# A change to a kernel

A Trainium2 kernel in Tile. Each change is traced through the code before it is run; then its result is given, and at the end why.

## The inputs

From the reference program:

~~~python
D_MODEL = 1024
BATCH = 1
SEQ = 256
DEPTH = 2
DEC_BATCH = 1
DEC_SEQ = 1024
PAST_LEN = 256
GRID_W = 64
N_EVEN = (DEPTH + 1) // 2
N_ODD = DEPTH // 2
EPS = 1e-6
ROPE_BASE = 10000.0
NEG_INF = -1e30
Q_BLOCK = 128
A_HEADS = 16
A_KV_HEADS = 4
A_HEAD_DIM = 64
A_WIDTH = A_HEADS * A_HEAD_DIM
A_KV_WIDTH = A_KV_HEADS * A_HEAD_DIM
WINDOW = 128
BLOCK = 128
B_HEADS = 4
B_HEAD_DIM = 256
B_WIDTH = B_HEADS * B_HEAD_DIM
B_CHUNK = 64
B_CONV = 3
C_HEADS = 16
C_NOPE = 64
C_ROPE = 32
C_VDIM = 64
C_Q_RANK = 384
C_KV_RANK = 256
C_WIDTH = C_HEADS * C_VDIM
AB_SIZES = [A_WIDTH, A_KV_WIDTH, A_KV_WIDTH, A_WIDTH, B_WIDTH, B_WIDTH, B_WIDTH, B_WIDTH, B_WIDTH, 4 * B_HEADS]
AB_IN = sum(AB_SIZES)
AB_SPLITS = [sum(AB_SIZES[:i + 1]) for i in range(len(AB_SIZES) - 1)]
C_SIZES = [C_Q_RANK, C_KV_RANK, C_ROPE, C_WIDTH]
C_IN = sum(C_SIZES)
C_SPLITS = [sum(C_SIZES[:i + 1]) for i in range(len(C_SIZES) - 1)]
kernel_name = "hybrid_dit_swa_mlstm_mla_step"
F32 = jnp.float32
~~~

The reference program's inputs, by name, type and shape:

~~~text
x_prompt: float32 [1, 256, 1024]
x_sample: float32 [1, 1024, 1024]
cache_a_k: float32 [1, 1, 256, 4, 64]
cache_a_v: float32 [1, 1, 256, 4, 64]
state_b_mem: float32 [1, 1, 2, 4, 256, 256]
state_b_norm: float32 [1, 1, 2, 4, 256]
state_b_max: float32 [1, 1, 2, 4]
cache_c_kv: float32 [1, 1, 256, 256]
cache_c_krope: float32 [1, 1, 256, 32]
c: float32 [1, 1024]
c_ctx: float32 [1024]
norm_g: float32 [2, 1024]
w_mod: float32 [2, 1024, 3072]
b_mod: float32 [2, 3072]
w_in_ab: float32 [1, 1024, 7696]
sink_a: float32 [1, 16]
conv_b: float32 [1, 3, 2048]
gate_bias_b: float32 [1, 16]
norm_b: float32 [1, 1024]
w_out_ab: float32 [1, 2048, 1024]
w_in_c: float32 [1, 1024, 1696]
q_norm_c: float32 [1, 384]
w_qb_c: float32 [1, 384, 1536]
kv_norm_c: float32 [1, 256]
w_kvb_c: float32 [1, 256, 2048]
w_out_c: float32 [1, 1024, 1024]
final_norm: float32 [1024]
~~~

## The kernel

This version passes the check below. Parts that the changes do not touch are left out, as marked.

~~~python
import itertools
from contextlib import ExitStack
from functools import partial
import numpy as np
import concourse.bass as bass
import concourse.tile as tile
from concourse import mybir
F32 = mybir.dt.float32
F32R = mybir.dt.float32r
BF16 = mybir.dt.bfloat16
AF = mybir.ActivationFunctionType
ALU = mybir.AluOpType
AX = mybir.AxisListType
PSUM = bass.MemoryType.PSUM
DRAM = bass.MemoryType.DRAM
D = 1024
TS = 1024
TP = 256
T = TS + TP
PAST = 256
NT = T // 128
KD = D // 128
# ... lines 23 to 25 left out
CHUNKS = [(0, 512), (512, 512), (1024, 256)]
O_QA, O_KA, O_VA, O_ZA = 0, 1024, 1280, 1536
O_QB, O_KB, O_VB, O_OB, O_ZB, O_G = 2560, 3584, 4608, 5632, 6656, 7680
def _rope_tables(n_tok, width, grid_w=64, base=10000.0):
    half = width // 4
# ... lines 31 to 46 left out
def _constants():
# ... lines 48 to 57 left out
    rst = np.ones((128, T), f32)
# ... lines 59 to 62 left out
        "k_ropea": np.concatenate([ca, sa], axis=1),
        "k_ropec": np.concatenate([cc, sc], axis=1),
        "k_rst": rst,
    }
class Kern:
    def __init__(self, tc, I, O, dbg):
# ... lines 69 to 74 stand in the diff
        else:
            f()
    def sc(self, pool, shape, dt, tag, bufs=2):
        return self.t(pool, shape, dt, *(("scr", RING) if pool is self.ring else (tag, bufs)))
    def nm(self, s):
        self.uid += 1
        return f"{s}_{self.uid}"
    def mm(self, out, lhsT, rhs, start, stop):
        return self.nc.tensor.matmul(out, lhsT, rhs, start=start, stop=stop)
    def tr(self, out, in_):
        p = in_.shape[0]
        self.nc.tensor.transpose(out, in_, self.ident[:p, :p])
    def t(self, pool, shape, dt, tag, bufs=None):
        return pool.tile(shape, dt, tag=tag, name=self.nm(tag), **({"bufs": bufs} if bufs else {}))
    def set_psum(self, **banks):
        for p in getattr(self, "psum", {}).values():
            p.release()
        self.psum = {k: self.tc.alloc_tile_pool(name=self.nm("ps" + k), bufs=n, space=PSUM, reuse_waits="tile")
                     for k, n in banks.items()}
        for p in reversed(list(self.psum)):
            self.psum[p] = self.psum.pop(p)
    def bank(self, k):
        return self.t(self.psum[k], [128, 512], F32, k)
    def ps(self):
        return self.bank("mm" if "mm" in self.psum else "S")
    def psS(self):
        return self.bank("S")
    def psT(self):
        return self.bank("T")
    def psV(self):
        return self.bank("V")
    def dma(self, out, in_):
        f = lambda a: a.bitcast(F32) if a.dtype == F32R else a
        self.nc.sync.dma_start(f(out), f(in_))
    def dma_act(self, out, in_):
        self.nc.scalar.dma_start(out, in_)
def body(tc, I, O, dbg=None, stop_at=None):
    K = Kern(tc, I, O, dbg)
    with ExitStack() as ctx:
        K.const = ctx.enter_context(tc.tile_pool(name="const", bufs=1))
        K.dram = ctx.enter_context(tc.tile_pool(name="dram", bufs=1, space=DRAM))
        K.left = lambda n: tc.alloc_tile_pool(name=n, bufs=1, side="left", reuse_waits="tile")
        K.right = lambda n: tc.alloc_tile_pool(name=n, bufs=1, side="right", reuse_waits="tile")
        K.set_psum(S=6, T=2)
# ... lines 119 to 122 left out
def pipelined(gens, ahead):
    waiting = []
    for g in gens:
        for use in g:
            waiting.append(use)
            if len(waiting) > ahead:
                waiting.pop(0)()
            yield
    for use in waiting:
        use()
class Flow:
    def __init__(self):
        self.now, self.due = 0, {}
    def later(self, f, n):
        self.due.setdefault(self.now + n, []).append(f)
    def step(self):
        for f in self.due.pop(self.now, ()):
            f()
    def drain(self):
        while self.due:
            self.now += 1
            self.step()
def setup_consts(K):
# ... lines 146 to 148 left out
    K.small = small
    K.ident = small[:, 0, :]
    K.mbf = c.tile([128, 3, 128], BF16, tag="mbf", name="mbf")
# ... lines 152 to 156 left out
    K.vpad = unit[:, 1:5].rearrange("p (a e) -> p a e", a=2)
    K.sel = [unit[:, 1:3], unit[:, 0:2]]
    K.mhalf = c.tile([128, 1], F32, tag="mhalf", name="mhalf")
# ... lines 160 to 162 left out
    K.condT = c.tile([128, 16], F32, tag="condT", name="condT")
# ... lines 164 to 169 left out
    ps = K.ps()
# ... lines 171 to 174 left out
    K.gcol = c.tile([128, 16], F32, tag="gcol", name="gcol")
    ps = K.ps()
# ... lines 177 to 180 left out
    K.bcol = sp.tile([128, 16], F32, tag="bcol", name="bcol")
    ps = K.ps()
# ... lines 183 to 185 left out
    K.modd = [K.t(K.dram, [2, 3 * D], F32, f"modd{l}") for l in range(2)]
    K.A = [None, None]
    K.Bm = [None, None]
# ... lines 189 to 199 left out
        K.A[l], K.Bm[l] = [c.tile([128, 2, 8], F32, tag=f"{n}{l}", name=f"{n}{l}") for n in "AB"]
    ps = K.ps()
# ... lines 202 to 214 left out
def mod_ab(K, l, mv):
    nc, c = K.nc, K.const
    A = c.tile([128, 2, 8], F32, tag=f"A{l}", name=f"A{l}")
    B = c.tile([128, 2, 8], F32, tag=f"B{l}", name=f"B{l}")
# ... lines 219 to 222 left out
    K.A[l], K.Bm[l] = A, B
def mod_steps(K, p, blocks, ahead, width=512):
# ... lines 225 to 227 left out
    def ask():
# ... lines 229 to 233 left out
    def total(l, f, acc):
        ps = K.ps()
# ... lines 236 to 241 left out
    for _ in range(ahead):
# ... lines 243 to 262 left out
class DenseBlock:
    def __init__(self, K, wp, cols, fn, bufs, width, src="w_in_ab"):
        self.K, self.wp, self.cols, self.fn, self.bufs, self.width = K, wp, cols, fn, bufs, width
        self.src, self.w, self.wf, self.asked = K.I[src][0], [], [], 0
    def ask(self):
        K, F, a = self.K, sum(n for _, n in self.cols), 2 * self.asked
        wf = K.t(self.wp, [128, 2, self.width], F32, "wf", 2)[:, :, 0:F]
        o = 0
        for c0, n in self.cols:
            K.dma(wf[:, :, o:o + n], self.src[a * 128:(a + 2) * 128, c0:c0 + n].rearrange("(k p) f -> p k f", p=128))
            o += n
        self.asked += 1
        self.wf.append(wf)
    def split(self):
        K, F, wf = self.K, sum(n for _, n in self.cols), self.wf.pop(0)
        for k in range(2):
            wh, wl = [K.t(self.wp, [128, self.width], F32R, n, 2 * self.bufs)[:, 0:F] for n in ("wh", "wl")]
            K.nc.scalar.copy(wh, wf[:, k])
            K.nc.gpsimd.tensor_sub(wl, wf[:, k], wh.bitcast(F32))
            self.w.append((wh, wl))
    def load(self):
        while len(self.w) < KD:
            if self.asked < KD // 2 and len(self.wf) < 2:
                self.ask()
            else:
# ... lines 288 to 294 stand in the diff
                    yield u.cost / 2
            units = units[2:]
        for u in units:
            for half in range(2):
                u.products(half)
                if half or u.cost > 1:
                    yield min(u.cost, 1)
class Unit:
    def __init__(self, K, w, fs, F, h, l, done, across):
        self.K, self.w, self.fs, self.F, self.h, self.l, self.done, self.across = K, w, fs, F, h, l, done, across
        self.n = F if across else h.shape[2]
        self.cost = 2 if self.n == 512 else 1
    def products(self, half):
        K = self.K
        if not half:
            self.ps = K.ps()
        for k in range(half * KD // 2, (half + 1) * KD // 2):
            a, b = [t[:, self.fs:self.fs + self.F] for t in self.w[k]]
            h, l = self.h[:, k, :], self.l[:, k, :]
            for i, (x, y) in enumerate(((h, a), (h, b), (l, a)) if self.across else ((a, h), (a, l), (b, h))):
                K.mm(self.ps[0:128, 0:self.n], x, y, k + i == 0, k == KD - 1 and i == 2)
# ... lines 316 to 323 left out
def weave(main, n, side, total, lag=0):
    spent = 0
    for i in range(n):
        next(main, None)
        while spent * n < (i + 1 - lag) * total:
            spent += next(side, total)
    for _ in side:
        pass
class Dense:
    def __init__(self, blocks):
        self.blocks, self.mods, self.t = blocks, iter(()), -3
    def run(self, *args):
        for _ in self.stream(*args):
            pass
    def stream(self, n, step=0):
        for _ in range(n):
            b = self.blocks.pop(0)
            b.load()
            if self.blocks:
                self.blocks[0].load()
            for cost in b.run():
                self.t += cost if step else 0
                while step and self.t >= step:
                    next(self.mods, None)
                    self.t -= step
                yield cost
    def units(self, n):
        for _ in range(n):
            b = self.blocks.pop(0)
# ... lines 353 to 358 stand in the diff
            b.when = now + 3
        elif b.wf and len(b.w) < 2 * b.bufs - KD and now >= b.when:
            b.split()
def mod_cols(K, l, sp):
    nc = K.nc
    rows = K.t(sp, [32, 128], F32, "modrow", 1)
    for a in range(2):
        K.dma(rows[a * 16:(a + 1) * 16, :], K.modd[l][a, 0:2 * D].rearrange("(k p) -> k p", p=128))
    ps = K.psT()
    K.tr(ps[:, 0:32], rows)
# ... lines 369 to 371 left out
def gate_rows(K, p, l):
    return [gate_row(K, p, l, cd, f"gate{cd}") for cd in range(2)]
def gate_row(K, p, l, cd, tag="gate"):
    t = K.t(p, [128, D], F32, tag, 1)
    K.dma(t, K.modd[l][cd:cd + 1, 2 * D:3 * D].to_broadcast([128, D]))
# ... lines 377 to 384 left out
def hT_chunk(K, l, ci, xs_tiles, tmp_pool):
# ... lines 386 to 388 left out
    A, B = K.A[l], K.Bm[l]
    for k in range(KD):
        ps = K.psT()
# ... lines 392 to 395 left out
        hh = K.hTh[ci][:, k, :]
        hl = K.hTl[ci][:, k, :]
        nc.scalar.copy(hh, t[:, 0:N])
        (nc.gpsimd if k % 3 == 2 else nc.vector).tensor_sub(hl, t[:, 0:N], hh.bitcast(F32))
def xT_tile(K, x, xT):
    for a in range(0, KD, 4):
        ps = K.psT()
        for k in range(4):
            K.tr(ps[:, k * 128:(k + 1) * 128], x[:, (a + k) * 128:(a + k + 1) * 128])
        dst, src = xT[:, a:a + 4, :], ps.rearrange("p (k t) -> p k t", k=4)
# ... lines 406 to 409 left out
def xT_mod(K, l, ci, k, t):
    nc = K.nc
    cd = 0 if ci < 2 else 1
    hh, hl = K.hTh[ci][:, k, :], K.hTl[ci][:, k, :]
# ... lines 414 to 416 left out
def norm_x(K, pool, x, bufs=5):
# ... lines 418 to 420 left out
    nc.scalar.activation(xs, x, AF.Square, accum_out=ss)
# ... lines 422 to 424 left out
def x_src(K, tt):
    if tt < 8:
        return K.I["x_sample"][0, tt * 128:(tt + 1) * 128, :]
    return K.I["x_prompt"][0, (tt - 8) * 128:(tt - 7) * 128, :]
# ... lines 429 to 432 left out
def rope(K, pool, ps, P, tok0, N, tab, rot, eng=None):
# ... lines 434 to 441 left out
def split_out(K, pool, src, P, N, scale, dh, dl, eng=None):
    nc = K.nc
    src = src[0:P, 0:N]
# ... lines 445 to 465 left out
def split_to(K, pool, src, P, N, scale, dh, dl, l=None):
    nc = K.nc
    src = src[0:P, 0:N]
# ... lines 469 to 487 left out
def silu2_out(K, pool, ps, N, dst, tag="sz_th"):
# ... lines 489 to 493 left out
def layer_ab(K):
    nc, I = K.nc, K.I
    left, right = K.left, K.right
    d = K.d = {}
    dram = lambda shape, dt, n: K.t(K.dram, shape, dt, n)
# ... lines 499 to 508 left out
    K.hTh, K.hTl = [], []
    hp = right("hT0")
    for ci, (t0, N) in enumerate(CHUNKS):
        K.hTh.append(hp.tile([128, KD, N], F32R, tag=f"hh{ci}", name=f"hTh{ci}"))
        K.hTl.append(hp.tile([128, KD, N], F32R, tag=f"hl{ci}", name=f"hTl{ci}"))
    wp = K.wp = right("w0")
# ... lines 515 to 521 left out
        nc.scalar.activation(jk, x, AF.Square, accum_out=ss)
# ... lines 523 to 527 left out
    blocks = [DenseBlock(K, wp, [(O_VA, 256), (O_G, 16)], partial(a_values, K, gt), 6, 272)]
    dense = Dense(blocks)
# ... lines 530 to 550 left out
    xs, ks = iter(range(NT)), iter(range(KD))
# ... lines 552 to 559 left out
    sp.release()
    gp = left("gates")
    tp = right("scr")
    K.ring = tp
    K.cvp = right("conv")
    for h in range(4):
        blocks += b_proj(K, wp, tp, h)
    blocks.append(DenseBlock(K, wp, [(O_KA, 256)], partial(a_keys, K), 6, 272))
    for g in range(4):
        blocks += a_proj(K, wp, g)
    mp = left("mod")
    dense.mods = mod_steps(K, mp, mods, 4)
    K.tp = gtp = left("gtmp")
    dense.run(1, 1)
    weave(gates(K, gp, gtp, gt), 5, dense.stream(1, 1), 10)
    dense.run(3, 1)
    for _ in dense.mods:
        pass
    mod_cols(K, 1, mp)
# ... lines 579 to 626 stand in the diff
    hp = K.hp1 = right("hT1")
    K.hTh, K.hTl = [], []
    for ci, (t0, N) in enumerate(CHUNKS):
        K.hTh.append(hp.tile([128, KD, N], F32R, tag=f"hh{ci}", name=f"h1Th{ci}"))
        K.hTl.append(hp.tile([128, KD, N], F32R, tag=f"hl{ci}", name=f"h1Tl{ci}"))
    wp = K.w1 = right("w1")
    sp = right("cst")
    K.cblocks = c_blocks(K)
    K.cblocks[0].load()
    xst = []
    for tt in range(NT):
        if tt in (0, 8):
            gate = gate_row(K, p, 0, tt // 8)
        y = out_tile(K, p, [(d["aT"][tt], 4, 8)], wt, gate, K.y1[tt], 4, xb=2)
        K.dma(K.y2[tt], y)
        xst.append(norm_x(K, sp, y, 4))
        ci, i = chunk_of(tt)
        if i == CHUNKS[ci][1] // 128 - 1:
            hT_chunk(K, 1, ci, xst, sp)
            xst = []
    sp.release()
# ... lines 648 to 666 stand in the diff
        a = K.t(p, [128, nk, 128], F32, "o_a", 2)[:, 0:n, :]
        o = 0
        for i in range(0, len(src), 3):
            m = src[i + 2] - src[i + 1]
            K.dma(a[:, o:o + m, :], src[i][src[i + 1]:src[i + 2]].rearrange("k p t -> p k t"))
            o += m
        ah = K.t(p, [128, nk, 128], F32R, "o_ah", 2)[:, 0:n, :]
        al = K.t(p, [128, nk, 128], F32R, "o_al", 2)[:, 0:n, :]
        nc.scalar.copy(ah, a)
        nc.vector.tensor_sub(al, a, ah.bitcast(F32))
        parts += [(ah[:, k, :], al[:, k, :]) for k in range(n)]
    last = len(parts) - 1
    for n in range(2):
        sl = slice(n * 512, (n + 1) * 512)
        ps = K.ps()
        for i, ((ah, al), (wh, wl)) in enumerate(zip(parts, wt)):
            K.mm(ps, ah, wh[:, sl], i == 0, False)
            K.mm(ps, ah, wl[:, sl], False, False)
            K.mm(ps, al, wh[:, sl], False, i == last)
        nc.vector.tensor_mul(y[:, sl], ps, gate[:, sl])
        (nc.vector if fast else nc.gpsimd).tensor_add(y[:, sl], y[:, sl], x[:, sl])
# ... lines 688 to 690 left out
def a_values(K, gt, wt):
    nc, I, d, tp = K.nc, K.I, K.d, K.tp
# ... lines 693 to 705 left out
def a_keys(K, wt):
    nc, I, d, tp = K.nc, K.I, K.d, K.tp
# ... lines 708 to 717 left out
    def out(pt, j):
        ko = K.sc(tp, [128, 512], F32, "rp_s")[:, 0:256].rearrange("p (a f) -> p a f", a=2)
        nc.vector.tensor_copy(ko, pt[:, 0:256].rearrange("p (a f) -> p a f", a=2))
        K.later(lambda: K.dma(
            K.O["new_cache_a_k"][0, 0, :, 2 * j:2 * j + 2, :].rearrange("(a p) g d -> p a (g d)", p=128), ko))
# ... lines 723 to 733 left out
    def done(j, ci, ps):
        t0, N = CHUNKS[ci]
        if ci < 2:
            K.later(partial(rope_split, K, tp, ps, t0, N, 0.125, d["kh"][j][:, t0:t0 + N], d["kl"][j][:, t0:t0 + N]))
        else:
            K.later(partial(prompt, ps, j))
        if ci == 1:
            K.later(partial(cached, j))
    return [unit_T(K, wt, j * 128, ci, partial(done, j, ci)) for j in range(2) for ci in range(3)]
def a_sinks(K, ap):
    nc = K.nc
    K.sink = ap.tile([128, 16], F32, tag="sink", name="sink")
    K.dma(K.sink, K.I["sink_a"].to_broadcast([128, 16]))
def a_proj(K, wp, g):
    d = K.d
    def plain(ps, N, dh, dl):
        split_to(K, K.tp, ps, 128, N, None, dh, dl, l=K.sc(K.tp, [128, 512], F32R, "so_l"))
    def q_done(ci, j, ps):
        t0, N = CHUNKS[ci]
        dst = [d[s][g][j * 128:(j + 1) * 128, t0:t0 + N] for s in ("qh", "ql")]
        K.later(partial(rope_split, K, K.tp, ps, t0, N, None, *dst) if ci < 2 else partial(plain, ps, N, *dst))
    def z_done(ci, j, ps):
        t0, N = CHUNKS[ci]
        K.later(partial(silu2_out, K, K.tp, ps, N, d["sza"][g][j * 128:(j + 1) * 128, t0:t0 + N]))
    def units(done):
# ... lines 759 to 842 stand in the diff
    K.dma(cw, I["conv_b"][0].rearrange("j (k p) -> (j k) p", p=128))
    K.cw = pp.tile([128, 3, 16], F32, tag="cw", name="cw")
    ps = K.psT()
    K.tr(ps[:, 0:48], cw)
    pv = ps[:, 0:48].rearrange("p (j k) -> p j k", j=3)
    nc.vector.tensor_scalar(K.cw[:, :, 0:8], pv[:, :, 0:8], 0.5, None, ALU.mult)
    nc.vector.tensor_scalar(K.cw[:, :, 8:16], pv[:, :, 8:16], 1.0 / 32, None, ALU.mult)
    nb = gp.tile([8, 128], F32, tag="nbr", name="nbr")
    K.dma(nb, I["norm_b"].rearrange("a (k p) -> (a k) p", p=128))
    K.nb = pp.tile([128, 8], F32, tag="nb", name="nb")
    ps = K.psT()
    K.tr(ps[:, 0:8], nb)
    nc.vector.tensor_scalar(K.nb, ps[:, 0:8], 0.5, None, ALU.mult)
    n0 = gp.tile([16, 128], F32, tag="n0r", name="n0r")
    K.dma(n0, I["state_b_norm"][0, 0].rearrange("d h (j p) -> (d h j) p", p=128))
    K.n0 = pp.tile([128, 2, 4, 2, 2], F32, tag="n0", name="n0")
    K.n1 = pp.tile([128, 2, 4, 2], F32, tag="n1", name="n1")
    nc.vector.memset(K.n0, 0.0)
    ps = K.psT()
    K.tr(ps[:, 0:16], n0)
# ... lines 863 to 879 left out
    nc.scalar.activation(e, e, AF.Exp, scale=-1.0)
# ... lines 881 to 898 left out
    for src, dst in ((GI, LI), (GF, LF)):
        yield
        for c0, n in ((0, 4), (4, 4), (8, 2)):
# ... lines 902 to 911 left out
    B = gp.tile([36, T], F32, tag="gB", name="gB")
# ... lines 913 to 918 left out
    for lo, hi, ini in ((0, TS, True), (TS, T, False)):
# ... lines 920 to 924 left out
    O = K.O["new_state_b_max"]
# ... lines 926 to 930 left out
    for X in (mp, mn, bl):
# ... lines 932 to 958 left out
    nc.scalar.activation(M, M, AF.Exp, scale=-1.0)
# ... lines 960 to 967 left out
    K.w0 = pp.tile([128, 2, 4, NT], F32, tag="w0b", name="w0b")
# ... lines 969 to 972 left out
    K.cols = []
    for nm, src in (("cv", v), ("cws", ws), ("cem", M)):
        col = pp.tile([128, NT, 36], F32, tag=nm, name=nm)
        ps = K.psT()
# ... lines 977 to 986 left out
    def taken(pre, ps, ci, qk, j):
        N = CHUNKS[ci][1]
        p = K.sc(tp, [128, 516], F32, "cpre")
        pre.append(p)
        nc.scalar.copy(p[:, 1:N + 1], ps[:, 0:N])
        if ci != 1:
            nc.vector.memset(p[:, 0:1], 0.0)
        else:
            nc.vector.tensor_copy(pre[0][:, 513:514], ps[:, 0:1])
            nc.vector.tensor_copy(p[:, 0:1], pre[0][:, 512:513])
            K.later(partial(conv, pre[0], 0, qk, j))
        if ci:
            nc.vector.memset(p[:, N + 1:N + 2], 0.0)
            K.later(partial(conv, p, ci, qk, j), 3 - ci)
    def conv(p, ci, qk, j):
        t0, N = CHUNKS[ci]
# ... lines 1003 to 1043 left out
class Visit:
# ... lines 1045 to 1050 left out
    def __init__(self, K, bp, h, st, kept, c, dr, sample, first, last, other, turn=False):
        self.K, self.bp, self.h, self.st, self.kept = K, bp, h, st, kept
        self.c, self.dr, self.sample, self.first, self.other, self.turn = c, dr, sample, first, other, turn
        self.key, self.col = (dr, sample), 32 * dr + h
        self.zero = first and not sample
        self.renew = not (sample and last)
        self.final = last and not sample
        self.keyed = self.renew if not other else not (sample and first)
    def load(self):
        K, d, h, c, dr = self.K, self.K.d, self.h, self.c, self.dr
# ... lines 1061 to 1084 left out
        K, I, h, dr = self.K, self.K.I, self.h, self.dr
# ... lines 1086 to 1093 left out
    def load_gate(self):
        if not self.other:
            self.tho = self.K.t(self.bp, [128, 256], F32, "tho", 3)
            self.K.dma(self.tho, self.part(512))
# ... lines 1098 to 1102 left out
        K, nc = self.K, self.K.nc
# ... lines 1104 to 1107 left out
    def weighted(self):
        K, nc = self.K, self.K.nc
        if not self.zero:
            self.qw = K.t(self.bp, [128, 2, 128], F32, "qw", 1)
            nc.gpsimd.tensor_mul(self.qw, self.parts()[1], self.wi.to_broadcast([128, 2, 128]))
    def parts(self):
        return [self.X[:, o:o + 256].bitcast(F32).rearrange("p (j t) -> p j t", j=2) for o in (0, 256)]
    def scores(self):
        if self.other:
            K, (kT, qT) = self.K, self.parts()
            self.S = K.psT()
            for j in range(2):
                K.tr(self.S[:, j * 128:(j + 1) * 128], kT[:, j, :])
            for j in range(2):
                K.mm(self.S[:, 256:384], kT[:, j, :], qT[:, j, :], j == 0, j == 1)
# ... lines 1123 to 1125 left out
        K, nc, c, um = self.K, self.K.nc, self.c, self.um
# ... lines 1127 to 1145 left out
    def split(self):
        K, nc = self.K, self.K.nc
        if not self.other and self.turn:
            k = self.kept[self.c]
            self.km, self.sd = k.km, k.both[:, 0]
        if self.renew:
            ws = K.cols[1][:, self.c, self.col:self.col + 1]
            self.kh, self.kl = [K.t(self.bp, [128, 256], F32R, n, 1) for n in ("kwh", "kwl")]
            nc.scalar.mul(self.kh, self.km, ws)
            nc.vector.scalar_tensor_tensor(self.kl, self.km, ws, self.kh.bitcast(F32), ALU.mult, ALU.subtract)
        if not self.zero:
            self.qh, self.ql = [K.t(self.bp, [128, 2, 128], F32R, n, 1) for n in ("qh", "ql")]
            nc.scalar.copy(self.qh, self.qw)
            nc.vector.tensor_sub(self.ql, self.qw, self.qh.bitcast(F32))
    def products(self):
        K = self.K
        vh, vl = self.X[:, 512:770], self.X[:, 770:1028]
        sh, sl = self.sd[:, 0, :], self.sd[:, 1, :]
# ... lines 1164 to 1181 left out
        K, nc, c = self.K, self.K.nc, self.c
# ... lines 1183 to 1192 left out
    def normal(self):
        K, nc, out = self.K, self.K.nc, self.H
        r = K.t(self.bp, [128, 1], F32, "hr", 4)
        nc.vector.tensor_scalar(r, out[:, 256:257], -1.0, K.cols[2][:, self.c, self.col:self.col + 1], ALU.mult, ALU.max)
        nc.vector.tensor_max(r, out[:, 256:257], r)
        nc.vector.reciprocal(r, r)
        if self.other:
            self.ho = K.t(self.bp, [128, 256], F32, "ho", 3)
            nc.scalar.activation(self.ho, out[:, 0:256], AF.Copy, scale=r[:, 0:1])
            return
        if self.turn:
            self.ho = self.kept[self.c].ho
        self.hh = K.t(self.bp, [128, 256], F32, "hh", 4)
        nc.vector.scalar_tensor_tensor(self.hh, out[:, 0:256], r[:, 0:1], self.ho, ALU.mult, ALU.add)
# ... lines 1207 to 1223 left out
    def gated(self):
        if not self.other:
            K = self.K
            for j in range(2):
                s = slice(j * 128, (j + 1) * 128)
                K.nc.vector.scalar_tensor_tensor(self.hh[:, s], self.pt[:, s], K.nb[:, 2 * self.h + j:2 * self.h + j + 1],
                                                 self.sz[:, s], ALU.mult, ALU.mult)
# ... lines 1231 to 1244 left out
    def store(self):
        if not self.other:
            self.K.dma(self.K.d["bT"][self.c][2 * self.h:2 * self.h + 2].rearrange("j p t -> p j t"),
                       self.hh.rearrange("p (j t) -> p j t", j=2))
def visits(K, bp, h):
    st, kept = {}, {}
    v = lambda *a: Visit(K, bp, h, st, kept, *a)
# ... lines 1252 to 1254 left out
        if i == 1:
            out += [v(8, 0, False, True, False, True), v(9, 1, False, True, False, True)]
    for i in range(4, 8):
        out += [v(i, 0, True, False, i == 7, False, i == 4), v(7 - i, 1, True, False, i == 7, False, i == 4)]
        if i == 4:
            out += [v(9, 0, False, False, True, False), v(8, 1, False, False, True, False)]
# ... lines 1261 to 1267 stand in the diff
    for s in range(slots):
        flow.now = s
        for o, name in Visit.STEPS:
            i, odd = divmod(s - lead - o, 2)
            if not odd and 0 <= i < len(vs):
                getattr(vs[i], name)()
        flow.step()
        while spent * slots < (s + 1) * total:
# ... lines 1276 to 1282 stand in the diff
    K.nc.vector.tensor_copy(n, pt[0:16, 0:128])
    K.dma(K.O["new_state_b_norm"][0, 0].rearrange("d h (j p) -> (d h j) p", p=128), n)
QSC = float((64 + 32) ** -0.5)
def c_blocks(K):
    d = K.dc = {}
    dram = lambda shape, dt, n: K.t(K.dram, shape, dt, n)
    d["qr"] = [[dram([128, T], F32R, f"cqr{s}{j}") for j in range(4)] for s in range(2)]
    d["kr"] = [dram([32, 1536], F32R, f"ckr{s}") for s in range(2)]
    d["sz"] = [dram([128, T], F32, f"csz{j}") for j in range(8)]
    d["aT"] = [dram([KD, 128, 256], F32, f"caT{c}") for c in range(5)]
    def z_block(z, wt):
        def done(ci, j, ps):
            t0, N = CHUNKS[ci]
            silu2_out(K, K.w1, ps, N, d["sz"][2 * z + j][:, t0:t0 + N])
        return [unit_T(K, wt, j * 128, ci, partial(done, ci, j)) for ci in range(3) for j in range(2)]
    def u_block(b, wt):
        def done(tt, ps):
            K.nc.scalar.copy(K.u[tt][:, b * 336:b * 336 + 336], ps[:, 0:336])
# ... lines 1301 to 1327 left out
def k_rope(K, ci):
    t0, N = CHUNKS[ci] if ci < 3 else (0, 256)
# ... lines 1330 to 1332 left out
    src = rope(K, K.cu, pt, 32, t0, N, K.rtab, ROT8) if ci < 2 else pt
    o = (0, 512, 1280, 1024)[ci]
    split_out(K, K.cu, src[0:32, 0:N], 32, N, None, *[K.dc["kr"][s][:, o:o + N] for s in range(2)])
def split_sb(K, src, h, l, scale=None):
# ... lines 1337 to 1343 left out
def layer_c(K):
    nc, I, d = K.nc, K.I, K.dc
    left, right = K.left, K.right
# ... lines 1347 to 1350 left out
    K.kvb = cu.tile([128, 256], F32, tag="kvb", name="kvb")
    K.dma(K.kvb, I["kv_norm_c"].to_broadcast([128, 256]))
    K.rtab = cu.tile([128, 2, TS], F32, tag="rtabc", name="rtabc")
    K.cc = cu.tile([128, 2, 288], F32, tag="cc", name="cc")
    K.u = [cu.tile([128, 672], F32, tag=f"u{t}", name=f"u{t}") for t in range(NT)]
    dense = Dense(K.cblocks)
# ... lines 1357 to 1361 left out
    ps = K.psT()
# ... lines 1363 to 1369 left out
    dense.mods = mod_steps(K, cu, [(1, 2 * D + f) for f in range(0, D, 256)], 4, 256)
    dense.run(3, 0.8)
    for _ in dense.mods:
# ... lines 1373 to 1379 left out
    wp = right("cw")
# ... lines 1381 to 1391 left out
    for ci, (t0, N) in enumerate(CHUNKS):
# ... lines 1393 to 1426 left out
    K.set_psum(S=3, T=3, V=1, mm=1)
# ... lines 1428 to 1439 left out
        if tt in (0, 8):
            fin["gate"] = gate_row(K, p, 1, tt // 8)
        src = d["aT"][tt // 2][:, :, (tt % 2) * 128:(tt % 2) * 128 + 128]
        dst = K.O["y_sample"][0, tt * 128:(tt + 1) * 128] if tt < 8 else K.O["y_prompt"][0, (tt - 8) * 128:(tt - 7) * 128]
# ... lines 1444 to 1456 left out
    K.ps = K.psS
    for tt in range(4, NT):
# ... lines 1459 to 1463 left out
    def __init__(self, K, wp, cq, ckv):
        self.K, self.wp, self.cq, self.ckv = K, wp, cq, ckv
        self.w, self.KV, self.Q, self.queue = {}, [], [], []
        self.wv = {}
        self.use, self.ahead, self.tail = self.uses(), 0, None
    def add_set(self, pool):
        K, kr, n = self.K, self.K.dc["kr"], len(self.KV)
# ... lines 1471 to 1479 left out
        tiles = []
# ... lines 1481 to 1483 left out
        self.V = {(p, c): tiles[i] for p, row in enumerate(self.SLOTS) for c, i in enumerate(row)}
    def add_queries(self, pool):
        K = self.K
        for c, (_, N) in enumerate(CHUNKS):
# ... lines 1488 to 1493 left out
        K, wp, nc = self.K, self.wp, self.K.nc
# ... lines 1495 to 1501 left out
        kk = [K.t(wp, [128, 2, 2, 64], F32R, f"wk{s}", 1) for s in "hl"]
# ... lines 1503 to 1506 left out
        K, wp, nc = self.K, self.wp, self.K.nc
# ... lines 1508 to 1525 left out
        ps = self.K.ps()
        self.products(ps, self.w[p][1], [t[c] for t in self.ckv], 2)
        self.spread(ps, self.KV[p % 2], slice(c * 512, (c + 1) * 512))
    def values(self, q, c, i):
        K = self.K
        ps = K.ps()
# ... lines 1532 to 1534 left out
        src = ps.rearrange("p (j g h d) -> p j g h d", j=2, g=2, h=2)
# ... lines 1536 to 1539 left out
        K, (t0, N) = self.K, CHUNKS[ci]
        ps = K.ps()
# ... lines 1542 to 1559 left out
        for _ in self.scores(p):
# ... lines 1561 to 1576 left out
        K, nc, ap, keys = self.K, self.K.nc, self.ap, self.KV[p % 2]
        for t0, par in ((t0, par) for t0 in range(0, T, 256) for par in range(2)):
# ... lines 1579 to 1644 left out
        K, nc = self.K, self.K.nc
# ... lines 1646 to 1695 left out
def kernel(**inputs):
# ... lines 1697 to 1699 left out
    arrays, I, O = {}, {}, {}
    feeds = {n: np.ascontiguousarray(inputs[n]) for n in _INS}
    feeds.update(_constants())
    for n, a in feeds.items():
        arrays[f"in_{n}"] = a
        I[n] = nc.dram_tensor(f"in_{n}", a.shape, mybir.dt.from_np(a.dtype), kind="ExternalInput").ap()
    for n, shape in _OUTS:
        O[n] = nc.dram_tensor(f"out_{n}", shape, F32, kind="ExternalOutput").ap()
# ... lines 1708 to 1711 left out
~~~

## The check

Each version is built for the chip and then run in the instruction-level simulator with its race detector on. The run must end, and the outputs must be finite and agree with the reference within bounds. A version can fail by a data race, a semaphore race, a deadlock, NaN or inf, wrong values, a read of memory that it has not written, or a refusal by the build. The simulator fills memory that was never written with NaN and refuses most reads of bytes that still belong to an earlier tile. Tile gives a tile its slot at its first write; tiles of one tag take their slots in the order in which the code first writes them, while other ready work may be reordered; a deadlock over slots is found when the kernel is built.

## Change 1, to the kernel above

~~~diff
--- before.py
+++ after.py
@@ -69,6 +69,7 @@
         self.tc, self.nc, self.I, self.O, self.dbg = tc, tc.nc, I, O, dbg
         self.uid = 0
         self.flow = self.ring = None
+        self.pairs = False
     def later(self, f, n=1):
         if self.flow:
             self.flow.later(f, n)
@@ -288,7 +289,7 @@
                 self.split()
     def run(self):
         units = self.fn(self.w)
-        if self.K.flow:
+        if self.K.pairs:
             for half in range(2):
                 for u in units[0:2]:
                     u.products(half)
@@ -353,6 +354,8 @@
             b.load()
             yield from b.run()
     def pump(self, now):
+        if not self.blocks:
+            return
         b = self.blocks[0]
         if b.asked < KD // 2 and len(b.wf) < 2:
             b.ask()
@@ -579,48 +582,45 @@
     gtp.release()
     mp.release()
     K.tp = tp
+    K.y1 = [K.t(K.dram, [128, D], F32, f"y1_{t}") for t in range(NT)]
+    K.y2 = [K.t(K.dram, [128, D], F32, f"y2_{t}") for t in range(NT)]
+    w = I["w_out_ab"][0]
+    open_pools = {}
+    def release():
+        for pool in (K.rpool, tp, wp, hp):
+            pool.release()
+        K.ring = None
+        p = open_pools["p"] = right("wo1")
+        wt = open_pools["wt"] = load_wout(K, p, w, [8, 9, 10, 11, 12, 13, 14, 15, 0, 1, 2, 3])
+        gate = open_pools["gate"] = gate_rows(K, p, 0)
+        steps = out_steps(K, p, range(9), wt, lambda tt: gate[0 if tt < 8 else 1], lambda tt: x_src(K, tt),
+                          lambda tt: ((d["bT"][tt], 0, 6), (d["bT"][tt], 6, 8, d["aT"][tt], 0, 4)), lambda tt: K.y1[tt])
+        next(steps)
+        return steps
     K.set_psum(S=3, mm=3, T=2)
     bp = left("mls")
+    K.flow = Flow()
     with K.tc.manual_schedule():
+        K.pairs = True
         beside_memory(K, bp, dense, 20, 200)
-    bp.release()
-    K.set_psum(D=2, mm=1, V=1, T=2)
-    ap = left("att")
-    a_sinks(K, ap)
-    attn = pipelined([a_attn(K, ap, g) for g in range(4)], 2)
-    banks = itertools.cycle((partial(K.bank, "mm"), K.psT, K.psT))
-    def beside(n):
-        K.ps = lambda: next(banks)()
-        for i, cost in enumerate(dense.stream(5)):
-            if i == n:
-                del K.ps
-            yield cost
-    weave(attn, 21, beside(10), 50, 0)
-    K.rpool.release()
-    tp.release()
-    K.ring = None
-    wp.release()
-    hp.release()
-    p = right("wo1")
-    w = I["w_out_ab"][0]
-    ks = [8, 9, 10, 11, 12, 13, 14, 15, 0, 1, 2, 3]
-    wt = load_wout(K, p, w, ks)
-    K.y1 = [K.t(K.dram, [128, D], F32, f"y1_{t}") for t in range(NT)]
-    K.y2 = [K.t(K.dram, [128, D], F32, f"y2_{t}") for t in range(NT)]
-    gate = gate_rows(K, p, 0)
-    def first_part(tts):
-        for tt in tts:
-            srcs = [(d["bT"][tt], 0, 6), (d["bT"][tt], 6, 8, d["aT"][tt], 0, 4)]
-            K.dma(K.y1[tt], out_tile(K, p, srcs, wt, gate[0 if tt < 8 else 1], x_src(K, tt), 6))
-            yield 1
-    weave(attn, 4 * NT + 1 - 21, first_part(range(9)), 9, 7)
-    K.ps = lambda: next(banks)()
-    for _ in first_part(range(9, NT)):
-        pass
+        K.pairs = False
+        bp.release()
+        gp.release()
+        K.set_psum(D=2, mm=1, V=1, T=2)
+        ap = left("att")
+        a_sinks(K, ap)
+        steps = beside_attention(K, ap, dense, release, None, 50, 18)
+        for _ in steps:
+            K.flow.now += 1
+            K.flow.step()
+        K.flow.drain()
+    K.flow = None
+    p = open_pools["p"]
+    for tt in range(9, NT):
+        srcs = [(d["bT"][tt], 0, 6), (d["bT"][tt], 6, 8, d["aT"][tt], 0, 4)]
+        K.dma(K.y1[tt], out_tile(K, p, srcs, open_pools["wt"], open_pools["gate"][1], x_src(K, tt), 6))
     p.release()
     ap.release()
-    gp.release()
-    del K.ps
     K.set_psum(S=5, T=3)
     p = left("wo2")
     wt = load_wout(K, p, w, range(4, 8))
@@ -648,19 +648,25 @@
     p.release()
 def load_wout(K, p, src, ks):
     nc = K.nc
-    stage = [K.t(p, [128, D], F32, "o_y", 2) for _ in range(2)]
-    out = [[p.tile([128, D], F32R, tag=f"{t}{i}", name=K.nm(t)) for t in ("woh", "wol")] for i in range(len(ks))]
-    for i, (k, (wh, wl)) in enumerate(zip(ks, out)):
-        wf = stage.pop(0) if stage else K.t(p, [128, D], F32, "o_y", 2)
-        K.dma(wf, src[k * 128:(k + 1) * 128, :])
+    K.wbufs = 2 * len(ks) + 2
+    out = []
+    def split(i, wf):
+        wh, wl = out[i]
         nc.scalar.copy(wh, wf)
         (nc.gpsimd if i % 3 else nc.vector).tensor_sub(wl, wf, wh.bitcast(F32))
+    def begin(i, wf):
+        out.append([K.t(p, [128, D], F32R, "w", K.wbufs) for _ in range(2)])
+        split(i, wf)
+    for i, k in enumerate(ks):
+        wf = K.t(p, [128, D], F32, "w", K.wbufs)
+        K.dma(wf, src[k * 128:(k + 1) * 128, :])
+        K.later(partial(begin, i, wf), 4 + 3 * i // 2)
     return out
 def out_tile(K, p, srcs, wt, gate, res, nk, each=None, xb=1, fast=False):
     nc = K.nc
     x = K.t(p, [128, D], F32, "o_x", xb)
     K.dma(x, res)
-    y = K.t(p, [128, D], F32, "o_y", 2)
+    y = K.t(p, [128, D], F32, "w", K.wbufs)
     parts = []
     for src in srcs:
         n = sum(src[i + 2] - src[i + 1] for i in range(0, len(src), 3))
@@ -759,84 +765,238 @@
         return lambda wt: [unit_T(K, wt, j * 128, ci, partial(done, ci, j)) for ci in range(3) for j in range(2)]
     q, z = units(q_done), units(z_done)
     return [DenseBlock(K, wp, [(o + g * 256, 256)], f, 6, 272) for o, f in ((O_QA, q), (O_ZA, z))]
-def a_attn(K, ap, g):
-    nc, d = K.nc, K.d
-    j, r = g // 2, (g % 2) * 64
-    kk = []
-    for nm in ("kh", "kl"):
-        t = K.t(ap, [128, 1536], F32R, "att_" + nm, 1)
-        for half in range(2):
-            K.dma(t[half * 64:half * 64 + 64, :], d[nm][j][r:r + 64, :])
-        kk.append(t)
-    kkh, kkl = kk
-    VA = K.t(ap, [128, 12, 128], F32R, "att_v", 1)
-    K.dma(VA, d["vhl"][:, :, g, :].rearrange("i p d -> p i d"))
-    for b in range(NT):
-        ts_ = slice(b * 128, (b + 1) * 128)
-        qs = K.t(ap, [128, 4, 128], F32R, "att_q", 2)
+class Attention:
+    ORDER = (0, 1, 2, 8, 3, 4, 5, 9, 6, 7)
+    LEAD = 12
+    def __init__(self, K, ap):
+        self.K, self.ap = K, ap
+        self.kk = [ap.tile([128, 1792], F32R, tag=f"att_k{s}", name=f"att_k{s}") for s in "hl"]
+        self.V = ap.tile([128, 14, 128], F32R, tag="att_v", name="att_v")
+        self.G = [Group(self, g, b) for g in range(4) for b in self.ORDER]
+        t = self.LEAD
+        self.use, self.score, self.ask = {}, {}, {}
+        for G in self.G:
+            G.t0, G.t1 = t, t + len(G.kbs) - 1
+            for i in range(len(G.kbs)):
+                self.use[t + i] = G, i
+            t += len(G.kbs)
+        self.end = t
+        s = t
+        for G in reversed(self.G):
+            for h in range(3, -1, -1):
+                s = min(s - 1, G.t0 - 7 + h)
+                self.score[s] = G, h
+            G.s0 = s
+        at = lambda tick, f: self.ask.setdefault(max(tick, 0), []).append(f)
+        for n, G in enumerate(self.G):
+            at(self.G[n - 1].s0 + 1 if n else 0, G.load)
+            at(G.t1 - 3, G.load_gate)
+        last = lambda g, bs, f: max([f(G) + 1 for G in self.G if G.g == g and G.b in bs], default=0)
+        for g in range(4):
+            for part, bs, gone in (("a", range(5), 1), ("c", range(8), 2), ("b", range(3, 8), 1), ("p", (8, 9), 1)):
+                at(last(g - gone, bs, lambda G: G.s0 + 3), partial(self.load_k, g, part))
+                at(last(g - gone, bs, lambda G: G.t1 + 2), partial(self.load_v, g, part))
+    def span(self, g, part):
+        return {"a": (0, 0, 4), "b": (4, 4, 4), "c": (8, 8 + 2 * (g % 2), 2), "p": (10, 12, 2)}[part]
+    def load_k(self, g, part):
+        src, dst, n = [128 * x for x in self.span(g, part)]
+        r = (g % 2) * 64
+        for t, nm in zip(self.kk, ("kh", "kl")):
+            for half in range(2):
+                self.K.dma(t[half * 64:half * 64 + 64, dst:dst + n], self.K.d[nm][g // 2][r:r + 64, src:src + n])
+    def load_v(self, g, part):
+        src, dst, n = self.span(g, part)
+        self.K.dma(self.V[:, dst:dst + n, :], self.K.d["vhl"][src:src + n, :, g, :].rearrange("i p d -> p i d"))
+    def run(self, extra):
+        K, flow = self.K, self.K.flow
+        for i in range(self.end + 5):
+            flow.now += 1
+            for f in self.ask.get(i, ()):
+                f()
+            if i - 3 in self.use:
+                G, k = self.use[i - 3]
+                if k == len(G.kbs) - 1:
+                    G.out()
+            flow.step()
+            if i - 2 in self.score:
+                G, h = self.score[i - 2]
+                if h % 2:
+                    G.normal(h // 2)
+            if i - 1 in self.score:
+                G, h = self.score[i - 1]
+                G.peak(h)
+            if i - 1 in self.use:
+                G, k = self.use[i - 1]
+                G.split(k)
+            if i - 1 in self.score:
+                G, h = self.score[i - 1]
+                G.exp(h)
+            if i in self.use:
+                G, k = self.use[i]
+                G.turn(k)
+            av = self.use.get(i - 2)
+            if av and av[1]:
+                av[0].weighted(av[1])
+            if i in self.score:
+                G, h = self.score[i]
+                G.scores(h)
+            extra(i)
+            if av and not av[1]:
+                av[0].weighted(0)
+class Group:
+    def __init__(self, A, g, b):
+        self.A, self.g, self.b = A, g, b
+        if b < 8:
+            self.k0, self.k1 = max(0, (b - 1) * 128), min(1024, (b + 2) * 128)
+            c = 8 + 2 * (g % 2)
+            self.kbs = [*range(self.k0 // 128, self.k1 // 128), c, c + 1]
+        else:
+            self.k0 = self.k1 = 0
+            c = 12
+            self.kbs = [12, 13]
+        self.c0, self.off = c * 128, 512 - (self.k1 - self.k0)
+        self.w = 768 - self.off
+        self.P, self.D = {}, {}
+    def load(self):
+        K, d, g, b = self.A.K, self.A.K.d, self.g, self.b
+        self.q = K.t(self.A.ap, [128, 4, 128], F32R, "att_q", 2)
         for half, nm in enumerate(("qh", "ql")):
-            K.dma(qs[half * 64:half * 64 + 64], d[nm][g][:, ts_].rearrange("(h d) t -> d h t", d=64))
-        sz = K.t(ap, [128, 2, 128], F32, "att_z", 2)
-        K.dma(sz, d["sza"][g][:, ts_].rearrange("(j p) t -> p j t", p=128))
+            K.dma(self.q[half * 64:half * 64 + 64], d[nm][g][:, b * 128:(b + 1) * 128].rearrange("(h d) t -> d h t", d=64))
+    def load_gate(self):
+        K, d, g, b = self.A.K, self.A.K.d, self.g, self.b
+        self.sz = K.t(self.A.ap, [128, 2, 128], F32, "att_z", 2)
+        K.dma(self.sz, d["sza"][g][:, b * 128:(b + 1) * 128].rearrange("(j p) t -> p j t", p=128))
+    def scores(self, h):
+        K, (kh, kl), b, off, c0 = self.A.K, self.A.kk, self.b, self.off, self.c0
+        S = self.D[h] = K.t(K.psum["D"], [128, 1024], F32, "D")
+        q = self.q[:, h, :]
         if b < 8:
-            k0, k1 = max(0, (b - 1) * 128), min(1024, (b + 2) * 128)
-            nl = k1 - k0
-            kbs = [kb for kb in range(k0 // 128, k1 // 128)] + [8, 9]
-            c0 = 1024
-        else:
-            nl = 0
-            kbs = [10, 11]
-            c0 = 1280
-        off = 512 - nl
-        PP = []
-        for pr in range(2):
-            P = K.t(ap, [128, 2, 648], F32, "att_p", 6)
-            PP.append(P)
-            nm = K.t(ap, [128, 2], F32, "att_nm", 4)
-            den = K.t(ap, [128, 2], F32, "att_den", 4)
-            for hi in range(2):
-                h = 4 * g + 2 * pr + hi
-                S = K.t(K.psum["D"], [128, 1024], F32, "D")
-                q = qs[:, 2 * pr + hi, :]
-                if nl:
-                    K.mm(S[:, off:512], q, kkh[:, k0:k1], True, False)
-                    K.mm(S[:, off:512], q, kkl[:, k0:k1], False, False)
-                    if b > 0:
-                        K.mm(S[:, off:off + 128], K.mbf[:, 0, :], K.mbf[:, 1, :], False, b == 7)
-                    if b < 7:
-                        K.mm(S[:, 384:512], K.mbf[:, 0, :], K.mbf[:, 2, :], False, True)
-                K.mm(S[:, 512:768], q, kkh[:, c0:c0 + 256], True, False)
-                K.mm(S[:, 512:768], q, kkl[:, c0:c0 + 256], False, True)
-                nc.vector.tensor_copy(S[:, 768:769], K.sink[:, h:h + 1])
-                nc.vector.tensor_reduce(nm[:, hi:hi + 1], S[:, off:769], AX.X, ALU.max, negate=True)
-                nc.scalar.activation(P[:, hi, off - 128:641], S[:, off:769], AF.Exp, bias=nm[:, hi:hi + 1],
-                                     accum_out=den[:, hi:hi + 1])
-            nc.vector.reciprocal(den, den)
-            for hi in range(2):
-                pv = P[:, hi, off - 128:640]
-                nc.gpsimd.tensor_scalar(pv, pv, den[:, hi:hi + 1], 1.0, ALU.mult, ALU.mult)
-        yield partial(a_use, K, ap, PP, VA, kbs, off - 128, sz, g, b)
-def a_use(K, ap, PP, VA, kbs, off, sz, g, b):
-    nc, d = K.nc, K.d
-    av = K.psV()
-    for i, kb in enumerate(kbs):
-        T_ = K.psT()
-        for hh in range(4):
-            K.tr(T_[:, hh * 128:(hh + 1) * 128], PP[hh // 2][:, hh % 2, off + i * 128:off + (i + 1) * 128])
-        ph = K.t(ap, [128, 512], F32R, "att_ph", 2)
-        pl = K.t(ap, [128, 512], F32R, "att_pl", 2)
-        nc.scalar.copy(ph, T_)
-        nc.vector.tensor_sub(pl, T_, ph.bitcast(F32))
-        K.mm(av, VA[:, kb, :], ph, i == 0, False)
-        K.mm(av, VA[:, kb, :], pl, False, i == len(kbs) - 1)
-    avv = av.rearrange("p (j r t) -> p j r t", j=2, r=2)
-    o = K.t(ap, [128, 2, 128], F32, "att_o", 1)
-    nc.scalar.mul(o[0:64], avv[64:128, :, 0, :], 0.5)
-    nc.scalar.mul(o[64:128], avv[0:64, :, 1, :], 0.5)
-    nc.vector.scalar_tensor_tensor(o[0:64], avv[0:64, :, 0, :], 0.5, o[0:64], ALU.mult, ALU.add)
-    nc.vector.scalar_tensor_tensor(o[64:128], avv[64:128, :, 1, :], 0.5, o[64:128], ALU.mult, ALU.add)
-    nc.gpsimd.tensor_mul(sz, o, sz)
-    K.dma(d["aT"][b][2 * g:2 * g + 2].rearrange("j p t -> p j t"), sz)
+            K.mm(S[:, off:512], q, kh[:, self.k0:self.k1], True, False)
+            K.mm(S[:, off:512], q, kl[:, self.k0:self.k1], False, False)
+            if b > 0:
+                K.mm(S[:, off:off + 128], K.mbf[:, 0, :], K.mbf[:, 1, :], False, b == 7)
+            if b < 7:
+                K.mm(S[:, 384:512], K.mbf[:, 0, :], K.mbf[:, 2, :], False, True)
+        K.mm(S[:, 512:768], q, kh[:, c0:c0 + 256], True, False)
+        K.mm(S[:, 512:768], q, kl[:, c0:c0 + 256], False, True)
+    def peak(self, h):
+        K, ap, S = self.A.K, self.A.ap, self.D[h]
+        if h % 2 == 0:
+            P = K.t(ap, [128, 2, 648], F32, "att_p", 5) if self.b < 8 else K.t(ap, [128, 2, 264], F32, "att_pp", 2)
+            self.P[h // 2] = (P, K.t(ap, [128, 2], F32, "att_nm", 4),
+                              K.t(ap, [128, 2], F32, "att_den", 4))
+        i = 4 * self.g + h
+        K.nc.vector.tensor_copy(S[:, 768:769], K.sink[:, i:i + 1])
+        K.nc.vector.tensor_reduce(self.P[h // 2][1][:, h % 2:h % 2 + 1], S[:, self.off:769], AX.X, ALU.max, negate=True)
+    def exp(self, h):
+        P, nm, den = self.P[h // 2]
+        i = slice(h % 2, h % 2 + 1)
+        self.A.K.nc.scalar.activation(P[:, h % 2, 0:self.w + 1], self.D[h][:, self.off:769], AF.Exp,
+                                      bias=nm[:, i], accum_out=den[:, i])
+    def normal(self, pr):
+        P, _, den = self.P[pr]
+        nc = self.A.K.nc
+        nc.vector.reciprocal(den, den)
+        for i in range(2):
+            pv = P[:, i, 0:self.w]
+            nc.gpsimd.tensor_scalar(pv, pv, den[:, i:i + 1], 1.0, ALU.mult, ALU.mult)
+    def turn(self, k):
+        K, o = self.A.K, k * 128
+        self.T = K.psT()
+        for h in range(4):
+            K.tr(self.T[:, h * 128:(h + 1) * 128], self.P[h // 2][0][:, h % 2, o:o + 128])
+    def split(self, k):
+        K, ap = self.A.K, self.A.ap
+        ph, pl = [K.t(ap, [128, 512], F32R, n, 2) for n in ("att_ph", "att_pl")]
+        K.nc.scalar.copy(ph, self.T)
+        K.nc.vector.tensor_sub(pl, self.T, ph.bitcast(F32))
+        self.D[k, "p"] = ph, pl
+    def weighted(self, k):
+        K, kb = self.A.K, self.kbs[k]
+        if k == 0:
+            self.av = K.psV()
+        ph, pl = self.D[k, "p"]
+        K.mm(self.av, self.A.V[:, kb, :], ph, k == 0, False)
+        K.mm(self.av, self.A.V[:, kb, :], pl, False, k == len(self.kbs) - 1)
+    def out(self):
+        K, nc, sz = self.A.K, self.A.K.nc, self.sz
+        v = self.av.rearrange("p (j r t) -> p j r t", j=2, r=2)
+        o = K.t(self.A.ap, [128, 2, 128], F32, "att_o", 2)
+        nc.scalar.mul(o[0:64], v[64:128, :, 0, :], 0.5)
+        nc.scalar.mul(o[64:128], v[0:64, :, 1, :], 0.5)
+        nc.vector.scalar_tensor_tensor(o[0:64], v[0:64, :, 0, :], 0.5, o[0:64], ALU.mult, ALU.add)
+        nc.vector.scalar_tensor_tensor(o[64:128], v[64:128, :, 1, :], 0.5, o[64:128], ALU.mult, ALU.add)
+        def gated():
+            nc.gpsimd.tensor_mul(o, o, sz)
+            K.later(lambda: K.dma(K.d["aT"][self.b][2 * self.g:2 * self.g + 2].rearrange("j p t -> p j t"), o))
+        K.later(gated)
+def beside_attention(K, ap, dense, release, first, total, after):
+    A = Attention(K, ap)
+    units, steps, state = dense.units(5), None, [0, None]
+    n = int(A.end * 0.44)
+    def extra(i):
+        if i <= n:
+            while state[0] * n < i * total:
+                state[0] += next(units, total)
+            dense.pump(K.flow.now)
+        if i == n + 5:
+            state[1] = release()
+        if i > n + 5 + after:
+            next(state[1], None)
+    A.run(extra)
+    K.flow.drain()
+    return state[1]
+def out_steps(K, p, tts, wt, gate, res, srcs, dst, nk=6):
+    nc, tts = K.nc, list(tts)
+    T = [dict(tt=tt, a={}, s={}) for tt in tts]
+    def load(i, part):
+        if i < len(T):
+            a = T[i]["a"][part] = K.t(p, [128, nk, 128], F32, "o_a", 2)
+            o = 0
+            src = srcs(T[i]["tt"])[part]
+            for x in range(0, len(src), 3):
+                m = src[x + 2] - src[x + 1]
+                K.dma(a[:, o:o + m, :], src[x][src[x + 1]:src[x + 2]].rearrange("k p t -> p k t"))
+                o += m
+    def load_res(i):
+        if i < len(T):
+            T[i]["x"] = K.t(p, [128, D], F32, "o_x", 1)
+            K.dma(T[i]["x"], res(T[i]["tt"]))
+    def split(i, part):
+        if i < len(T):
+            ah, al = T[i]["s"][part] = [K.t(p, [128, nk, 128], F32R, n, 2) for n in ("o_ah", "o_al")]
+            nc.scalar.copy(ah, T[i]["a"][part])
+            nc.vector.tensor_sub(al, T[i]["a"][part], ah.bitcast(F32))
+            K.later(lambda: load(i + 1, part))
+    def taken(i, n, ps):
+        t, sl = T[i], slice(n * 512, (n + 1) * 512)
+        if n == 0:
+            t["y"] = K.t(p, [128, D], F32, "w", K.wbufs)
+        nc.vector.tensor_mul(t["y"][:, sl], ps, gate(t["tt"])[:, sl])
+        nc.gpsimd.tensor_add(t["y"][:, sl], t["y"][:, sl], t["x"][:, sl])
+        if n:
+            K.later(lambda: (load_res(i + 1), K.dma(dst(t["tt"]), t["y"])))
+    load_res(0)
+    for part in range(2):
+        load(0, part)
+        K.later(partial(split, 0, part), 4 + 2 * part)
+    yield
+    for i in range(len(T)):
+        for n in range(2):
+            sl = slice(n * 512, (n + 1) * 512)
+            ps = K.ps()
+            for q in range(4):
+                ah, al = T[i]["s"][q // 2]
+                for k in range(q * 3, q * 3 + 3):
+                    h, l, (wh, wl) = ah[:, k % nk, :], al[:, k % nk, :], wt[k]
+                    K.mm(ps, h, wh[:, sl], k == 0, False)
+                    K.mm(ps, h, wl[:, sl], False, False)
+                    K.mm(ps, l, wh[:, sl], False, k == 2 * nk - 1)
+                if n and q % 2:
+                    K.later(partial(split, i + 1, q // 2))
+                if q == 3:
+                    K.later(partial(taken, i, n, ps))
+                yield
 def gates(K, pp, gp, gt):
     nc, I = K.nc, K.I
     cw = gp.tile([48, 128], F32, tag="cwr", name="cwr")
@@ -1261,7 +1421,7 @@
     return out
 def beside_memory(K, bp, dense, n, total):
     vs = [v for h in range(4) for v in visits(K, bp, h)]
-    K.flow = flow = Flow()
+    flow = K.flow
     units, spent = dense.units(n), 0
     lead = -min(o for o, _ in Visit.STEPS)
     slots = lead + 2 * len(vs) + max(o for o, _ in Visit.STEPS)
@@ -1276,7 +1436,6 @@
             spent += next(units, total)
         dense.pump(s)
     flow.drain()
-    K.flow = None
     pt = K.psT()
     K.tr(pt[0:16, 0:128], K.n1.rearrange("p d h j -> p (d h j)"))
     n = K.t(bp, [16, 128], F32, "hh", 4)
~~~

### Trace

1. Hunks in order.
 - `Kern.pairs` is new, and `DenseBlock.run` tests it instead of `K.flow`.
 - `pump` returns when no block is left.
 - The layer's middle becomes one `manual_schedule` with `Flow`. `gp` is released before `att`, and `release()` swaps the right-hand pools for `wo1`.
 - `load_wout` puts staging, halves and the `y` tiles under one tag `w`, with `K.wbufs` slots.
 - `a_attn`/`a_use` become `Attention`/`Group`, with resident K [128,1792] and V [128,14,128]; tags are `att_p` 5, `att_pp` 2, `att_z` 2, `att_o` 2.
 - `out_steps` is new. `beside_memory` keeps the flow it finds.

2. Tick table. Group lengths in `ORDER` are 4,5,5,2,5,5,5,2,5,4, which sum to 42. With `LEAD` 12 the bases are 12, 54, 96 and 138, and `end` is 180. Running `s = min(s - 1, G.t0 - 7 + h)` backwards for base B gives s0 = B-7, B-3, B+1, B+5 (b8), B+9, B+14, B+18, B+22 (b9), B+26, B+31. The first s0 is 5, so no tick is negative. The four heads occupy consecutive ticks.

3. Are queries or gates read before they are projected? Blocks total 1+20+1+8 = 30 and 25 are consumed earlier, so the last five are z1, q2, z2, q3, z3, at 10 cost units each. `n` is int(79.2) = 79. The ends fall near ticks 16, 32, 47, 63 and 78. The g=1 gate load starts at 54, the g=2 query load at 54+31+1 = 86, and the g=3 one at 128. Each DRAM write is emitted before its reader.

4. Are resident keys overwritten too early? Part `a` (blocks 0-3) is used by b 0..4; b4 scores last at B+17 and the reload runs at B+18. Part `b` is used by b 3..7, last at B+34, and reloads at B+35; its first new reader is b3 of the next group. Part `c` alternates 8 and 10, matching `c = 8 + 2 * (g % 2)`. Part `p` goes to 12 from source 10. For V, `weighted` ends at t1+2 and the reload is at t1+3. Source columns 1024 and 1280 equal the old `c0`.

5. Widths. For nl=384, `off` is 128 and `w` is 640, so 641 columns fit in 648. For a prompt block, 257 fit in 264. `turn` reads up to `w` only, and `exp` wrote all of that. No column is unwritten.

6. PSUM. D takes 2×2 banks, plus mm 1, V 1 and T 2, giving 8. `exp` of one score precedes the next `scores`. `out` at t1+3 is the next group's t0+2, and it is emitted before `weighted(0)`, so one V bank works. For mm, 50/79 is below 1, so each tick emits at most one dense step; `done` defers the read one tick, and `flow.step()` runs before `extra`. With `pairs` false only one accumulator is open. The body of `rope_split` is left out, so its T use is not judged.

7. `att_p` with 5 slots: `peak` comes before `turn` within a tick. For b2, P0 is taken at B+2 while b0 (last turn B+3) and b1 hold two each, so 5. P1 at B+4 finds b0 gone. For b5, P0 at B+19 sees b3 (to B+20) and b4, so 5 again. At the wrap to the next b0, tick B+36 has b6 and b7, again 5. P1 always comes after a release. `att_pp` holds one prompt group at a time. `att_q` has two live. `att_ph` and `att_pl` have two live.

8. `att_z` with 2 slots: `load_gate` is at t1-3 and the last reader `gated` is at t1+4. For b2, t1 is B+13, so `out` is at B+16 and `gated` at B+17. For b3, t1 is B+20, so its `load_gate` is also at B+17, and `self.ask` runs before `flow.step()`. At that point b2, b8 and b3 are three tiles in two slots, with the third written in the text before the first's last reader. The same tie occurs for b1/b2/b8 and around b9. Does a cycle follow? The b3 load is an SP DMA. The reader is a GpSimd `tensor_mul(o, o, sz)`, whose `o` comes from ScalarE and VectorE work emitted at B+16, and whose `sz` was loaded long before. GpSimd work ahead of it needs only DMAs emitted before the b3 load. The SP queue therefore waits on GpSimd, which does not wait on SP. Under per-engine order this is only a stall. It would be a deadlock if `manual_schedule` forced one global order, and that implementation is not printed. The Trainium skill's overview says engines run their own instruction streams in parallel, which supports the per-engine reading only on the hardware side.

9. `att_o` with 2 slots: taken at t1+3, its DMA at t1+5. Two groups later is at least t1+10. Enough.

10. `release()` at tick 84. The last dense products are at 78, so five ticks or more of deferred work have run before the pools go. The release order (rpool, tp, wp, hp) is unchanged. `gp` holds `cols`, `w0`, `cw`, `nb`, `n0` and `n1`, all used only by the memory part and its conv, whose blocks are among the first 25.

11. `w` with 26 slots: twelve stagings come first. `begin` i runs at X+4+(3i)//2, with 12-i stagings and 2(i+1) halves live, so 14+i, at most 25. That leaves two for `y` once all are split. Steps start at X+19; q=3 at X+22 uses `wt[11]`, appended at X+20. `wt` is the same list object, so late appends are seen. In the later call with four rows and no flow, 10 slots hold 8 halves and two others, freed as `split` runs; this relies on allocation from a free pool.

12. `out_steps`: `split(0, part)` at X+4 and X+6 precedes the products. `split(i+1, 0)` follows q=1 of n=1, so `o_ah` has two live. `load` runs one tick after `split` has read the old tile. `taken` runs before the next `K.ps()`. `aT[tt][0:4]` needs g 0 and 1: `aT[0]` is stored by tick 62 and read at 84; `aT[1]` is read at 91; all of g=1 is stored by about 100, before `load(2, 1)` near 112. Nine tiles take 72 of the 82 remaining ticks, and tile 9 is done after the block.

13. Space. `wo1` was 24×4 KiB plus `o_y` 2×4 KiB, and is now 26×4 KiB, unchanged. `att` changes by +2048 (K), +1024 (V), +1024 (o) and -960 (P), so +3136 bytes. Releasing `gp` gives back at least 3×1440 + 320 = 4640 bytes, so the peak does not rise.

14. Remaining: `Flow.drain` leaves `now` advanced and `due` empty, so the second phase's keys lie ahead. `pump` now gets `K.flow.now`, which keeps rising past any `b.when`. `K.ps` is no longer overridden in `layer_ab`, so dropping `del K.ps` is consistent. Operand placements in `out` match the old ones, and GpSimd touches SBUF only.

15. Weighing: data order, coverage, slots and space close by count. The riskiest new access is the third `att_z` load at B+17, closed by `gated` depending on nothing SP issues after that load; the residual risk is a build deadlock if the order is global. A pass is forecast.

Verdict before the run: it passes the check (chance of passing: 69 in 100).

### Result

The version passed the check.

## Why change 1 passed

A near version deadlocked:

~~~text
DeadlockException: Deadlock detected!
Tile att_p_2936_13767 (needed by I-13776, InstActivation from kernel.py::887) is waiting for a slot of tag 'att_p' of pool 'att' (bufs=5); all of that tag's slots are held by att_p_2846_13362, att_p_2860_13439, att_p_2885_13548, att_p_2901_13614, att_p_2919_13689.
Tile wf_2959_13871 (needed by I-13872, InstDMACopy from kernel.py::109) is waiting for a slot of tag 'wf' of pool 'w0' (bufs=2); all of that tag's slots are held by wf_2892_13568, wf_2926_13725.
Tile T_2957_13857 (needed by I-13858, InstMatmult from kernel.py::87) is waiting for a slot of tag 'T' of pool 'psT_2789' (bufs=2); all of that tag's slots are held by T_2941_13777, T_2948_13817.
[cut]
~~~

From that version to this one (the hunks that bear on the fault; 4 others are left out):

~~~diff
--- before.py
+++ after.py
@@ -780,5 +785,5 @@
         for G in reversed(self.G):
             for h in range(3, -1, -1):
-                s = min(s - 1, G.t0 - 8 + h)
+                s = min(s - 1, G.t0 - 7 + h)
                 self.score[s] = G, h
             G.s0 = s
@@ -851,4 +856,5 @@
             self.kbs = [12, 13]
         self.c0, self.off = c * 128, 512 - (self.k1 - self.k0)
+        self.w = 768 - self.off
         self.P, self.D = {}, {}
     def load(self):
@@ -877,5 +883,6 @@
         K, ap, S = self.A.K, self.A.ap, self.D[h]
         if h % 2 == 0:
-            self.P[h // 2] = (K.t(ap, [128, 2, 648], F32, "att_p", 5), K.t(ap, [128, 2], F32, "att_nm", 4),
+            P = K.t(ap, [128, 2, 648], F32, "att_p", 5) if self.b < 8 else K.t(ap, [128, 2, 264], F32, "att_pp", 2)
+            self.P[h // 2] = (P, K.t(ap, [128, 2], F32, "att_nm", 4),
                               K.t(ap, [128, 2], F32, "att_den", 4))
         i = 4 * self.g + h
@@ -885,5 +892,5 @@
         P, nm, den = self.P[h // 2]
         i = slice(h % 2, h % 2 + 1)
-        self.A.K.nc.scalar.activation(P[:, h % 2, self.off - 128:641], self.D[h][:, self.off:769], AF.Exp,
+        self.A.K.nc.scalar.activation(P[:, h % 2, 0:self.w + 1], self.D[h][:, self.off:769], AF.Exp,
                                       bias=nm[:, i], accum_out=den[:, i])
     def normal(self, pr):
@@ -892,8 +899,8 @@
         nc.vector.reciprocal(den, den)
         for i in range(2):
-            pv = P[:, i, self.off - 128:640]
+            pv = P[:, i, 0:self.w]
             nc.gpsimd.tensor_scalar(pv, pv, den[:, i:i + 1], 1.0, ALU.mult, ALU.mult)
     def turn(self, k):
-        K, o = self.A.K, self.off - 128 + k * 128
+        K, o = self.A.K, k * 128
         self.T = K.psT()
         for h in range(4):
@@ -965,5 +972,5 @@
         t, sl = T[i], slice(n * 512, (n + 1) * 512)
         if n == 0:
-            t["y"] = K.t(p, [128, D], F32, "o_y", 2)
+            t["y"] = K.t(p, [128, D], F32, "w", K.wbufs)
         nc.vector.tensor_mul(t["y"][:, sl], ps, gate(t["tt"])[:, sl])
         nc.gpsimd.tensor_add(t["y"][:, sl], t["y"][:, sl], t["x"][:, sl])
~~~

The easiest place to break is `att_p` with five slots. A group takes its second tile at s0+3 and frees both in the `turn` at t1. `peak` now sends prompt groups to `att_pp`, so b3's second tile at B+12 finds only b2's two and its own first; the largest demand is five, at b2, b5, b0 and b1.

In the near version prompt tiles shared `att_p`, and `G.t0 - 8 + h` put scores one tick earlier. b3's second tile then fell at B+11, with b2's two, b8's two and b3's first as five holders; b2's last `turn` is at B+13. The message fits: I-13776 is an activation, hence `exp`, and `T_2941`, `T_2948`, `T_2957` fit the turns at B+11, B+12 and B+13. The third lacks a T slot because the ScalarE copy in `split` stands behind the blocked `exp`, and b2's tiles wait for that third turn. The group is likely; the message does not name it.

By the same count, the shared tag at `- 7` would still need a sixth tile at B+12 (not run). That slots come at first write, and that a slot cycle is found at build, is the task's rule; the slot waits are the message's.

On a chip. No chip run of this version is shown, and a pass in the simulator leaves that open.

The trace in hindsight. Step 7 decided it: its five-slot counts for b2, b5 and the wrap hold when recounted. It missed one more tie: b1's first tile at B-2 meets b7's two, live to B-1, and b0's two.

Step 7 is false in "P1 always comes after a release": in the first group b0's P1 is at tick 8 and the first `turn` is at 12. No fault follows, since slots are free there.

The result settles step 8's doubt about a build deadlock over the `att_z` ties in this version; it was left as a guess about `manual_schedule`. It also settles step 11's reliance on allocation from a free pool. Step 6 left the `rope_split` body unjudged.

To carry over. When tiles of a short group share a tag with longer groups in a software-pipelined schedule, count live tiles at every first write against the last reader, and check whether that reader needs another tag's slot held by work queued behind the waiting write.
